# A change to a kernel

A Trainium2 kernel in raw Bass for eight cores. Each change is traced through the code before it is run; then its result is given, and at the end why.

## The inputs

From the reference program:

~~~python
D_MODEL = 1024
BATCH = 8
SEQ = 2048
DEPTH = 2
CHUNK = 64
Q_BLOCK = 128
N_BRANCH = 3
BRANCH_WIDTH = D_MODEL // 2
ATT_HEADS = 4
ATT_QK_DIM = BRANCH_WIDTH // (2 * ATT_HEADS)
ATT_V_DIM = 2 * ATT_QK_DIM
ATT_QK_WIDTH = ATT_HEADS * 2 * ATT_QK_DIM
POOL_GROUPS = 4
POOL_WINDOWS = (2, 4, 8, 16)
POOL_GROUP_DIM = BRANCH_WIDTH // POOL_GROUPS
SGU_GROUPS = 4
SGU_BLOCK = 128
SGU_GROUP_DIM = BRANCH_WIDTH // SGU_GROUPS
IN_SPLIT_SIZES = (ATT_QK_WIDTH, ATT_QK_WIDTH, BRANCH_WIDTH, BRANCH_WIDTH,
                  BRANCH_WIDTH, BRANCH_WIDTH,
                  BRANCH_WIDTH, BRANCH_WIDTH, BRANCH_WIDTH)
IN_WIDTH = sum(IN_SPLIT_SIZES)
NORM_EPS = 1e-6
def setup_inputs(seed: int = 0) -> dict:
    key = jax.random.key(seed)
    ks = jax.random.split(key, 24)
    n = jax.random.normal
    L, D, W = DEPTH, D_MODEL, BRANCH_WIDTH
    return {
        "x": n(ks[0], (BATCH, SEQ, D), jnp.float32),
        "pre_norm_g": 1.0 + 0.05 * n(ks[1], (L, D), jnp.float32),
        "post_norm_g": 1.0 + 0.05 * n(ks[2], (L, D), jnp.float32),
        "w_in": n(ks[3], (L, D, IN_WIDTH), jnp.float32) * D ** -0.5,
        "lambda_q1": 0.1 * n(ks[4], (L, ATT_QK_DIM), jnp.float32),
        "lambda_k1": 0.1 * n(ks[5], (L, ATT_QK_DIM), jnp.float32),
        "lambda_q2": 0.1 * n(ks[6], (L, ATT_QK_DIM), jnp.float32),
        "lambda_k2": 0.1 * n(ks[7], (L, ATT_QK_DIM), jnp.float32),
        "attn_subln_g": 1.0 + 0.05 * n(ks[8], (L, ATT_V_DIM), jnp.float32),
        "pool_w": n(ks[9], (L, POOL_GROUPS, POOL_GROUP_DIM, POOL_GROUP_DIM), jnp.float32) * POOL_GROUP_DIM ** -0.5,
        "pool_b": 0.02 * n(ks[10], (L, POOL_GROUPS, POOL_GROUP_DIM), jnp.float32),
        "pool_scale": 1.0 + 0.1 * n(ks[11], (L, W), jnp.float32),
        "sgu_ln_g": 1.0 + 0.05 * n(ks[12], (L, W), jnp.float32),
        "sgu_ln_b": 0.02 * n(ks[13], (L, W), jnp.float32),
        "sgu_w": n(ks[14], (L, SGU_GROUPS, SGU_BLOCK, SGU_BLOCK), jnp.float32) * SGU_BLOCK ** -0.5,
        "sgu_b": 1.0 + 0.05 * n(ks[15], (L, SGU_GROUPS, SGU_BLOCK), jnp.float32),
        "w_branch": n(ks[16], (L, N_BRANCH, W, D), jnp.float32) * W ** -0.5,
        "w_merge": n(ks[17], (L, D, N_BRANCH * D), jnp.float32) * D ** -0.5,
        "b_merge": 0.02 * n(ks[18], (L, N_BRANCH * D), jnp.float32),
        "w_out": n(ks[19], (L, D, D), jnp.float32) * D ** -0.5,
    }
~~~

## The kernel

This version passes the check below. Parts that the changes do not touch are left out, as marked.

~~~python
import math
import numpy as np
import concourse.bass as bass
import concourse.mybir as mybir
from concourse.bass_utils import run_bass_kernel_spmd
F32 = mybir.dt.float32
BF16 = mybir.dt.bfloat16
AF = mybir.ActivationFunctionType
ALU = mybir.AluOpType
L = 2
T = 2048
D = 1024
NT = 16
EPS = 1e-6
# ... lines 15 to 48 left out
        self.at = {}
    def take(self, key, b):
        self.n[b] += 1
        self.at[key] = (b, self.n[b])
# ... lines 53 to 55 left out
def build():
    nc = bass.Bass("TRN2", target_bir_lowering=False)
    M = Mem()
    def din(name, shape):
        return nc.dram_tensor(name, shape, F32, kind="ExternalInput").ap()
    M.x_d = din("x", [T, D])
    M.w_in_d = din("w_in_p", [L, 128, 8, 4608])
    M.w_c_d = din("w_c", [L, 8, 128, SLOT])
    M.w_out_d = din("w_out_p", [L, 128, 8, 1024])
    M.pool_w_d = din("pool_w_p", [L, 128, 4, 128])
    M.sgu_w_d = din("sgu_wT", [L, 128, 4, 128])
    M.vec_pp_d = din("vec_pp", [128, L * NPP])
    M.pre_g_d = din("pre_g_rep", [128, L, 1024])
    M.post_g_d = din("post_g_rep", [128, L, 1024])
    M.ln_g_d = din("ln_g_rep", [128, L, 512])
    M.ln_b_d = din("ln_b_rep", [128, L, 512])
    M.sgu_b_d = din("sgu_b_rep", [128, L, 512])
    M.lam_d = din("lam_rep", [128, L, 4, 64])
    M.ident_d = din("ident", [128, 128])
    M.rcnt_d = din("rcnt", [128, 4, 16])
    M.mask_a_d = din("mask_a", [128, 128])
    M.mask_b_d = din("mask_b", [128, 64])
    M.y_d = nc.dram_tensor("y", [T, D], F32, kind="ExternalOutput").ap()
    sb = nc.alloc_sbuf_tensor
    M.X = sb("X", [128, NT, D], F32)
# ... lines 81 to 87 stand in the diff
    M.SW = sb("SW", [128, 4, 128], BF16)
    M.RCNT = sb("RCNT", [128, 4, 16], F32)
    M.ST = sb("ST", [128, 64], F32)
    M.ST2 = sb("ST2", [128, 64], F32)
    M.JL = sb("JL", [128, 2, 64], F32)
    M.MA = sb("MA", [128, 128], BF16)
    M.MB = sb("MB", [128, 64], BF16)
    M.NHALF = sb("NHALF", [128, 16], F32)
    M.OR = sb("OR", [128, 2, 4], F32)
    M.OSS = sb("OSS", [128, 4], F32)
# ... lines 98 to 142 stand in the diff
    pe_program(nc, M, S, B, last_use)
    act_program(nc, M, S, B)
    dve_program(nc, M, S, B)
    pool_program(nc, M, S, B, last_use)
    sp_program(nc, M, S, B)
    return nc
def ring_slot(l, kind):
    i = BLOCK_NO[(l, kind)]
    return i % NS, 16 * (i // NS + 1)
def pe_program(nc, M, S, B, last_use):
    pe = nc.tensor
    PS, HT, RING = M.PS, M.HT, M.RING
    seen = {}
    def filled(ins, key):
        b, n = B.at[key]
        ins.then_inc(S.full[b], 1)
    def open_bank(key, b):
        n = B.take(key, b)
        if n > 1:
            pe.wait_ge(S.drained[b], n - 1)
    def wait_drained(key):
        b, n = B.at[key]
        if seen.get(b, 0) < n:
            pe.wait_ge(S.drained[b], n)
            seen[b] = n
    def weights(l, kind):
        s, n = ring_slot(l, kind)
        pe.wait_ge(S.ring[s], n)
        return RING[:, s, :]
    def proj_fm(W, col0, tb, key, b):
        open_bank(key, b)
        for k in range(8):
            ins = pe.matmul(out=PS[:, b, :], lhsT=W[:, k, col0:col0 + 128], rhs=HT[:, k, tb * 512:(tb + 1) * 512],
                            start=(k == 0), stop=(k == 7))
        filled(ins, key)
    def proj_tm(W, t, key, b):
        open_bank(key, b)
        for k in range(8):
            ins = pe.matmul(out=PS[:, b, :], lhsT=HT[:, k, t * 128:(t + 1) * 128], rhs=W[:, k, :],
                            start=(k == 0), stop=(k == 7))
# ... lines 183 to 216 stand in the diff
            if h not in holder:
                holder[h] = k8(weights(l, f"QK{h}"), 256)
            key = ("QK", l, h, u)
            if k == 0:
                open_bank(key, b)
            col0, tb = (u // 4) * 128, u % 4
            ins = pe.matmul(out=PS[:, b, :], lhsT=holder[h][:, k, col0:col0 + 128],
                            rhs=HT[:, k, tb * 512:(tb + 1) * 512], start=(k == 0), stop=(k == 7))
# ... lines 225 to 231 left out
        def te_unit(h, qb):
# ... lines 233 to 236 left out
            for j in range(4):
                ins = pe.transpose(out=PS[:, 7, :].bitcast(BF16)[:, j * 128:(j + 1) * 128], in_=M.ONB[:, n % 2, j, :],
                                   identity=M.IDENT[:])
            filled(ins, key)
        def scores(g):
# ... lines 242 to 244 left out
            wait_drained(("QK", l, h, 4 + kt // 4))
            wait_drained(("QK", l, h, qb))
            if g < 2:
                pe.wait_ge(S.drained[b0], B.n[b0])
            open_bank(("S", l, g), b0 + 1)
            for m in range(2):
                rows = slice(64 * m, 64 * m + 64)
                ins = pe.matmul(out=PS[:, b0 + m, c0:512], lhsT=M.QK[rows, h % 2, 1, kt * 128:(kt + 1) * 128],
                                rhs=M.QK[rows, h % 2, 0, qb * 512 + c0:(qb + 1) * 512],
                                start=True, stop=(r < 0), skip_group_check=True)
            if r >= 0:
                for m in range(2):
                    rows = slice(64 * m, 64 * m + 64)
                    ins = pe.matmul(out=PS[:, b0 + m, c0:c0 + 64], lhsT=M.MA[rows, :], rhs=M.MB[rows, :],
                                    start=False, stop=True, skip_group_check=True)
            filled(ins, ("S", l, g))
        def weighted(g):
            h, qb, kt, r = ITEMS[g]
            wait_drained(("S", l, g))
            for j in range(max(r, 0), 4):
                for m in range(2):
                    b, c = o_place(j, m)
                    first = kt == 0 and c == 0
                    if first:
                        open_bank(("O", l, h, qb, b), b)
                    ins = pe.matmul(out=PS[:, b, c:c + 130], lhsT=M.PTB[:, g % 3, m, j * 128:(j + 1) * 128],
                                    rhs=M.VA[:, kt, h, 0:130], start=first, stop=(r == j), skip_group_check=True)
                    if (r, j, m) in ((1, 1, 0), (2, 2, 1), (3, 3, 1)):
                        filled(ins, ("O", l, h, qb, b))
        for n, (h, u) in enumerate(FIRST_QK):
# ... lines 275 to 281 stand in the diff
            if g + 2 < len(ITEMS):
                scores(g + 2)
            weighted(g)
            for kind, h, n in BACKGROUND[g]:
                if kind == "QK":
                    qk_unit(h, n, 7)
                else:
# ... lines 289 to 291 left out
        pe.wait_ge(S.pw, 16 * (l + 1))
        def pool_mm(ui, rr):
            g, hp = POOL_UNITS[ui]
            pe.wait_ge(S.pl, 8 * l + ui + 1)
            for j in range(2):
# ... lines 297 to 299 left out
                ins = pe.matmul(out=PS[:, b, :], lhsT=M.PW[:, g, :], rhs=M.PL[:, hp, j * 512:(j + 1) * 512],
                                start=True, stop=True)
                filled(ins, key)
        rr = 0
# ... lines 304 to 318 left out
        W = k8(weights(l, "SV"), 512)
# ... lines 320 to 324 left out
        def gc_su(u):
            tb, c = (u % 16) // 4, u % 4
# ... lines 327 to 332 left out
        pe.wait_ge(S.sw, 16 * (l + 1))
        pe.wait_ge(S.swz, l + 1)
        u = 8
        for t in range(NT):
            pe.wait_ge(S.vnb, 16 * l + t + 1)
            open_bank(("MX", l, t), t % 4)
            for g in range(4):
                ins = pe.matmul(out=PS[:, t % 4, g * 128:(g + 1) * 128], lhsT=M.VNB[:, t % 2, g * 128:(g + 1) * 128],
# ... lines 341 to 349 left out
        pe.wait_ge(S.ycp, 16 * (l + 1))
        pe.wait_ge(S.yc, 16 * (l + 1))
        wait_drained(("TE", l, 3, 3))
        Ys = (M.YA, M.YB, M.YC)
        rr = 0
        for hf in range(2):
            for c in range(8):
                W = weights(l, f"C{hf}_{c}")
                for tbl in range(2):
                    tb = 2 * hf + tbl
                    for n in range(3):
# ... lines 361 to 364 left out
                        for k in range(8):
                            ins = pe.matmul(out=PS[:, b, :], lhsT=W[:, (n * 8 + k) * 128:(n * 8 + k + 1) * 128],
                                            rhs=HT[:, k, tb * 512:(tb + 1) * 512], start=(k == 0), stop=(k == 7))
                        filled(ins, key)
                    for n in range(3):
                        b = rr % 8
                        rr += 1
                        key = ("BR", l, hf, c, tbl, n)
                        open_bank(key, b)
                        for k in range(4):
                            o = 3072 + (n * 4 + k) * 128
                            ins = pe.matmul(out=PS[:, b, :], lhsT=W[:, o:o + 128],
# ... lines 377 to 386 stand in the diff
                    key = ("WO", l, t, hc)
                    open_bank(key, b)
                    for k in range(8):
                        ins = pe.matmul(out=PS[:, b, :], lhsT=M.MG[:, k, tl * 128:(tl + 1) * 128], rhs=Wo[hc][:, k, :],
                                        start=(k == 0), stop=(k == 7))
                    filled(ins, key)
            last_use[(l, f"WO{hf}_0")] = ("WO", l, hf * 8 + 7, 0)
            last_use[(l, f"WO{hf}_1")] = ("WO", l, hf * 8 + 7, 1)
def act_program(nc, M, S, B):
    act = nc.scalar
    PS = M.PS
    def wait_full(key):
        b, n = B.at[key]
        act.wait_ge(S.full[b], n)
        return b
    def drain(ins, b):
# ... lines 403 to 440 stand in the diff
            drain(act.activation(out=M.PTB[:, g % 3, :, c0:512], in_=PS[:, b - 1:b + 1, c0:512], func=AF.Exp,
                                 scale=0.125), b)
        act.wait_ge(S.const, 2 * l + 2)
        def pm_out(ui):
            g, hp = POOL_UNITS[ui]
            for j in range(2):
                p = 2 * ui + j
# ... lines 448 to 450 left out
                drain(act.activation(out=M.TMPB[:, j, :], in_=PS[:, b, :], func=AF.Identity, scale=pp(l, 28 + g),
                                     bias=M.ST[:, 10 + g:11 + g]), b)
        for ui, (g, hp) in enumerate(POOL_UNITS):
            for j in range(2):
# ... lines 455 to 458 left out
                ins = act.copy(out=M.PIN[:, hp, c0:c0 + 512], in_=PS[:, b, :])
                if hp == 0 and j == 1:
                    if ui >= 1:
                        act.wait_ge(S.pl, 8 * l + ui)
                    ins = act.copy(out=M.PIN[:, 1, 16:32], in_=PS[:, b, 496:512])
                drain(ins, b)
            for j in range(2):
                tb = 2 * hp + j
                b = wait_full(("GB", l, ui, j))
                drain(act.activation(out=M.YB[:, g, tb * 512:(tb + 1) * 512], in_=PS[:, b, :], func=AF.Silu), b)
# ... lines 469 to 472 left out
        for t in range(NT):
            b = wait_full(("SV", l, t))
            drain(act.activation(out=M.GV[:, t, :], in_=PS[:, b, :], func=AF.Gelu), b)
        def gc_su(u):
            if u < 16:
                tb, c = u // 4, u % 4
                b = wait_full(("GC", l, u))
                drain(act.activation(out=M.YC[:, c, tb * 512:(tb + 1) * 512], in_=PS[:, b, :], func=AF.Silu), b)
            else:
                s = u - 16
                b = wait_full(("SU", l, s))
                if s >= 2:
                    act.wait_ge(S.ycp, 16 * l + s - 1)
                drain(act.activation(out=M.TMPC[:, s % 2, :], in_=PS[:, b, :], func=AF.Gelu), b)
        def norm(t):
            if t > 0:
                act.wait_ge(S.vnb, 16 * l + t)
            act.activation(out=M.VN[:], in_=M.GV[:, t, :], func=AF.Identity, scale=M.ST2[:, t:t + 1],
                           bias=M.ST2[:, 16 + t:17 + t]).then_inc(S.vn, 1)
# ... lines 492 to 494 left out
        act.activation(out=M.ST2[:, 32:48], in_=M.MV[:, :, 1], func=AF.Sqrt, scale=1.0, bias=EPS).then_inc(S.ssq, 1)
# ... lines 496 to 498 left out
        for t in range(NT):
            if t + 1 < NT:
                norm(t + 1)
            for _ in range(2):
                if u < 32:
                    gc_su(u)
# ... lines 505 to 511 stand in the diff
                        if before is not None:
                            pb, pn = B.at[("BR", l) + before + (n,)]
# ... lines 514 to 530 stand in the diff
    steps = [0]
    def wait_full(key):
        b, n = B.at[key]
        dve.wait_ge(S.full[b], n)
        return b
    def wait_drained(key):
        b, n = B.at[key]
        dve.wait_ge(S.drained[b], n)
    def drain(ins, b):
        ins.then_inc(S.drained[b], 1)
    def step(ins):
        ins.then_inc(S.dve, 1)
        steps[0] += 1
    def stepped():
# ... lines 545 to 590 stand in the diff
            drain(dve.tensor_copy(out=M.QK[:, h % 2, u // 4, cs], in_=PS[:, b, :]), b)
        def te_out(h, qb):
            b = wait_full(("TE", l, h, qb))
            ya = M.YA[:, h, qb * 512:(qb + 1) * 512]
            drain(dve.scalar_tensor_tensor(out=ya, in0=PS[:, b, :].bitcast(BF16)[:, 0:512], scalar=ST[:, 9:10], in1=ya,
                                           op0=ALU.mult, op1=ALU.mult), b)
        def o_out(h, qb, b, n):
            wait_full(("O", l, h, qb, b))
            a = 3 * (b - 4)
            drain(dve.tensor_copy(out=M.OS.rearrange("p j m c -> p (j m c)")[:, a * 130:(a + n) * 130],
                                  in_=PS[:, b, 0:n * 130]), b)
        def combine(h, qb, part):
            rs = [M.RS[:, :, m].unsqueeze(2).to_broadcast([128, 4, 128]) for m in range(2)]
            if part == 0:
                for b in range(4, 7):
# ... lines 606 to 612 stand in the diff
            elif part == 3:
                step(dve.tensor_tensor(out=M.OUN[:], in0=M.OUN[:], in1=M.T1[:], op=ALU.add))
            elif part == 4:
                step(dve.tensor_tensor(out=M.T1[:], in0=M.OUN[:], in1=M.OUN[:], op=ALU.mult))
            else:
                dve.tensor_reduce(out=M.OSS[:], in_=M.T1[:], op=ALU.add, axis=mybir.AxisListType.X).then_inc(S.oss, 1)
        def onb(h, qb):
            n = 4 * h + qb
            dve.wait_ge(S.orstd, 16 * l + n + 1)
            if n >= 2:
                wait_full(("TE", l, (n - 2) // 4, (n - 2) % 4))
            dve.tensor_tensor(out=M.ONB[:, n % 2, :, :], in0=M.OUN[:],
                              in1=M.OR[:, 1, :].unsqueeze(2).to_broadcast([128, 4, 128]), op=ALU.mult).then_inc(S.onb, 1)
        for h, u in FIRST_QK:
# ... lines 627 to 633 stand in the diff
                o_out(h, qb, r + 3, 2 if r == 3 else 3)
            for kind, hh, n in BACKGROUND[g]:
                if kind == "QK":
                    qk_out(hh, n)
                else:
                    te_out(hh, n)
            if r == 3:
                block, parts = (h, qb), COMBINE_AT[ITEMS[g + 1][1] if g + 1 < len(ITEMS) else 0]
                at = g
# ... lines 643 to 658 left out
        for ui, (g, hp) in enumerate(POOL_UNITS):
# ... lines 660 to 662 left out
            P = M.PIN[:, hp, :]
# ... lines 664 to 679 left out
            ins = dve.scalar_tensor_tensor(out=M.PL[:, hp, :], in0=src[:, d0:d0 + 1024], scalar=1.0 / w,
# ... lines 681 to 696 left out
        dve.wait_ge(S.ssq, l + 1)
        dve.reciprocal(out=ST2[:, 0:16], in_=ST2[:, 32:48]).then_inc(S.lnc, 1)
        dve.wait_ge(S.lnc, 2 * l + 1)
        dve.scalar_tensor_tensor(out=ST2[:, 16:32], in0=M.MV[:, :, 0], scalar=-1.0, in1=ST2[:, 0:16],
                                 op0=ALU.mult, op1=ALU.mult).then_inc(S.lnc, 1)
        for j in range(3):
            dve.wait_ge(S.lng[j], 16 * (l + 1))
        def norm(t):
            dve.wait_ge(S.vn, 16 * l + t + 1)
            step(dve.tensor_tensor(out=M.VN[:], in0=M.VN[:], in1=M.LNG[:, 0, :], op=ALU.mult))
            if t >= 2:
                wait_full(("MX", l, t - 2))
            stepped()
            dve.tensor_tensor(out=M.VNB[:, t % 2, :], in0=M.VN[:], in1=M.LNG[:, 1, :], op=ALU.add).then_inc(S.vnb, 1)
        norm(0)
        for t in range(NT):
            tb = t // 4
            if t + 1 < NT:
                norm(t + 1)
            b = wait_full(("MX", l, t))
            key = ("MX", l, t)
            drain(dve.tensor_tensor(out=M.GV[:, t, :], in0=PS[:, b, :], in1=M.LNG[:, 2, :], op=ALU.add), b)
            wait_drained(key)
            wait_drained(("GC", l, 4 * tb + 3))
            gated = [s for s in range(4 * tb, 4 * tb + 4) if 4 + s // 2 < t]
            if gated:
                dve.wait_ge(S.ycp, 16 * l + gated[-1] + 1)
            yc = M.YC[:, :, t * 128:(t + 1) * 128]
            dve.tensor_tensor(out=yc, in0=yc, in1=M.GV[:, t, :].rearrange("p (g i) -> p g i", g=4),
                              op=ALU.mult).then_inc(S.yc, 1)
        it = 0
        for hf in range(2):
            for c in range(8):
                for tbl in range(2):
                    done = 32 * l + it
                    for n in range(3):
                        wait_drained(("G", l, hf, c, tbl, n))
                        b = wait_full(("BR", l, hf, c, tbl, n))
                        if n < 2:
                            if done > 0:
# ... lines 737 to 765 stand in the diff
    def wait_drained(key):
        b, n = B.at[key]
        pool.wait_ge(S.drained[b], n)
    def load():
        i = nxt[0]
        if i >= len(BLOCKS):
            return
        nxt[0] += 1
        l, kind = BLOCKS[i]
        slot = M.RING[:, i % NS, :]
        if i >= NS:
            b, n = B.at[last_use[BLOCKS[i - NS]]]
            pool.wait_ge(S.full[b], n)
        if kind in WIN_OFF:
            c0, n = WIN_OFF[kind]
            out = slot[:, 0:8 * n].rearrange("p (k n) -> p k n", k=8)
            src = M.w_in_d[l, :, :, c0:c0 + n]
        elif kind.startswith("C"):
            out = slot
            src = M.w_c_d[l, int(kind.split("_")[1])]
        else:
            hc = int(kind.split("_")[1])
# ... lines 788 to 803 stand in the diff
            b, n = B.at[("MX", l - 1, NT - 1)]
            pool.wait_ge(S.full[b], n)
        pool.dma_start(out=M.PW[:], in_=M.pool_w_d[l]).then_inc(S.pw, 16)
# ... lines 807 to 815 stand in the diff
            pool.wait_ge(S.oss, 16 * l + n + 1)
            pool.tensor_scalar(out=M.OR[:, 0, :], in0=M.OSS[:], scalar1=1.0 / 128, scalar2=EPS, op0=ALU.mult,
                               op1=ALU.add).then_inc(S.oms, 1)
            pool.wait_ge(S.oms, 16 * l + n + 1)
            pool.tensor_tensor(out=M.OR[:, 1, :], in0=M.OR[:, 0, :], in1=M.NHALF[:, 0:4], op=ALU.pow).then_inc(S.orstd, 1)
        for ui in range(9):
# ... lines 822 to 824 left out
            if ui > 0:
                g, hp = POOL_UNITS[ui - 1]
                for j in range(2):
                    cs = slice((2 * hp + j) * 512, (2 * hp + j + 1) * 512)
                    wait_drained(("PM", l, ui - 1, j))
                    pool.tensor_tensor(out=M.YB[:, g, cs], in0=M.YB[:, g, cs], in1=M.TMPB[:, j, :],
                                       op=ALU.mult).then_inc(S.yb, 1)
        load()
        load()
        for s in range(16):
            tb, c = s // 4, s % 4
# ... lines 836 to 838 left out
            if t_hi >= 4 * tb:
                pool.wait_ge(S.yc, 16 * l + t_hi + 1)
            pool.tensor_tensor(out=M.YC[:, c, cs], in0=M.YC[:, c, cs], in1=M.TMPC[:, s % 2, :],
                               op=ALU.mult).then_inc(S.ycp, 1)
        load()
        it = 0
        for hf in range(2):
            for c in range(8):
                for tbl in range(2):
                    wait_drained(("BR", l, hf, c, tbl, 0))
                    wait_drained(("BR", l, hf, c, tbl, 1))
                    pool.tensor_tensor(out=M.M0[:], in0=M.M0[:], in1=M.M1[:], op=ALU.add).then_inc(S.m0, 1)
                    it += 1
                    wait_drained(("BR", l, hf, c, tbl, 2))
                    pool.wait_ge(S.m0, 32 * l + it)
                    if hf == 1 and c == 0 and tbl == 0:
                        b, n = B.at[("WO", l, 7, 1)]
# ... lines 856 to 886 stand in the diff
        sp.dma_start(out=M.y_d[t * 128:(t + 1) * 128, :], in_=M.X[:, t, :]).then_inc(S.out, 16)
    sp.wait_ge(S.out, 16 * NT)
def _prep_weights(inp):
    f = np.float32
    w_in = np.asarray(inp["w_in"], f)
    cols = list(range(1024, 1536)) + list(range(1536, 2048))
# ... lines 893 to 918 left out
    lam = np.stack([np.asarray(inp[k], f) for k in ("lambda_q1", "lambda_k1", "lambda_q2", "lambda_k2")], axis=1)
# ... lines 920 to 937 left out
    B = x.shape[0]
# ... lines 939 to 947 left out
~~~

## The check

Each version is built for the chip and then run in the instruction-level simulator with its race detector on. The run must end, and the outputs must be finite and agree with the reference within bounds. A version can fail by a data race, a semaphore race, a deadlock, NaN or inf, wrong values, a read of memory that it has not written, or a refusal by the build. The simulator fills memory that was never written with NaN and refuses most reads of bytes that still belong to an earlier tile.

## Change 1, to the kernel above

~~~diff
--- before.py
+++ after.py
@@ -81,7 +81,7 @@
     M.HT = sb("HT", [128, 8, T], BF16)
     M.YA = sb("YA", [128, 4, T], BF16)
     M.RING = sb("RING", [128, NS, SLOT], BF16)
-    M.GREP = sb("GREP", [128, D], F32)
+    M.POSTG = sb("POSTG", [128, D], F32)
     M.IDENT = sb("IDENT", [128, 128], BF16)
     M.VPP = sb("VPP", [128, L * NPP], F32)
     M.PW = sb("PW", [128, 4, 128], BF16)
@@ -98,45 +98,51 @@
     M.RS = sb("RS", [128, 4, 2], F32)
     M.PS = nc.alloc_psum_tensor("PS", [128, 8, 512], F32)
     tmp = nc.sbuf_tensor
-    with tmp("LAMV", [128, 4, 64], F32) as M.LAMV, tmp("VA", [128, NT, 4, 130], BF16) as M.VA, \
+    with tmp("PTB", [128, 3, 2, 512], BF16) as M.PTB, tmp("PAD", [128, 2560], F32), \
             tmp("OS", [128, 4, 2, 130], F32) as M.OS, tmp("OUN", [128, 4, 128], F32) as M.OUN, \
-            tmp("T1", [128, 4, 128], F32) as M.T1:
-        with tmp("PTB", [128, 3, 2, 512], BF16) as M.PTB, tmp("QK", [128, 2, 2, T], BF16) as M.QK:
+            tmp("T1", [128, 4, 128], F32) as M.T1, tmp("VA", [128, NT, 4, 130], BF16) as M.VA, \
+            tmp("QK", [128, 2, 2, T], BF16) as M.QK, tmp("ONB", [128, 2, 4, 128], BF16) as M.ONB:
+        pass
+    with tmp("YB", [128, 4, T], BF16) as M.YB, tmp("YC", [128, 4, T], BF16) as M.YC:
+        M.XS = M.YB[:, :, 0:D]
+        with tmp("LAMV", [128, L, 4, 64], F32) as M.LAMV:
             pass
-        with tmp("XS", [128, 2, D], BF16) as M.XS, tmp("JA", [128, D], BF16) as M.JA:
-            pass
-    with tmp("YB", [128, 4, T], BF16) as M.YB, tmp("YC", [128, 4, T], BF16) as M.YC:
         with tmp("PIN", [128, 2, NP], F32) as M.PIN, tmp("WA", [128, NP], F32) as M.WA, \
                 tmp("WB", [128, NP], F32) as M.WB, tmp("PL", [128, 2, 1024], BF16) as M.PL, \
-                tmp("T16", [128, 16], F32) as M.T16, tmp("TMPB", [128, 2, 512], BF16) as M.TMPB, \
-                tmp("ONB", [128, 2, 4, 128], BF16) as M.ONB:
+                tmp("T16", [128, 16], F32) as M.T16, tmp("TMPB", [128, 2, 512], BF16) as M.TMPB:
             pass
         with tmp("LNG", [128, 3, 512], F32) as M.LNG, tmp("GV", [128, NT, 512], BF16) as M.GV, \
                 tmp("TMPC", [128, 2, 512], BF16) as M.TMPC, tmp("VN", [128, 512], F32) as M.VN, \
                 tmp("VNB", [128, 2, 512], BF16) as M.VNB, tmp("BST", [128, NT, 6], F32) as M.BST, \
                 tmp("MV", [128, NT, 2], F32) as M.MV:
             pass
-        with tmp("MG", [128, 8, 1024], BF16) as M.MG, tmp("GT", [128, 3, 512], BF16) as M.GT, \
-                tmp("M0", [128, 512], F32) as M.M0, tmp("M1", [128, 512], F32) as M.M1, \
-                tmp("OT", [128, 2, 512], F32) as M.OT, tmp("JC", [128, 512], BF16) as M.JC:
-            pass
+        with tmp("MG", [128, 8, 1024], BF16) as M.MG, tmp("GT", [128, 3, 512], BF16) as M.GT:
+            with tmp("M0", [128, 512], F32) as M.M0, tmp("M1", [128, 512], F32) as M.M1, \
+                    tmp("PREG", [128, D], F32) as M.PREG:
+                pass
+            with tmp("OT", [128, 2, 512], F32) as M.OT:
+                pass
+        M.JUNK = M.GT.rearrange("p n c -> p (n c)")[:, 0:D]
+    M.XSS, M.PSS, M.XMS, M.XR = M.ST[:, 16:32], M.ST[:, 32:48], M.ST[:, 48:64], M.ST2[:, 48:64]
+    M.PMS, M.PR = M.ST2[:, 0:16], M.ST2[:, 16:32]
     sem = nc.alloc_semaphore
     S = Mem()
     S.vpp, S.rcnt, S.ident, S.mask = sem("vpp_in"), sem("rcnt_in"), sem("ident_in"), sem("mask_in")
-    S.x = [sem(f"x_in{g}") for g in range(4)]
+    S.x = [sem(f"x_in{t}") for t in range(NT)]
     S.ring = [sem(f"ring_in{s}") for s in range(NS)]
-    S.grep, S.pw, S.sw, S.lamv = sem("grep_in"), sem("pw_in"), sem("sw_in"), sem("lamv_in")
+    S.preg, S.postg, S.pw, S.sw, S.lamv = sem("preg_in"), sem("postg_in"), sem("pw_in"), sem("sw_in"), sem("lamv_in")
     S.lng = [sem(f"lng_in{j}") for j in range(3)]
     S.out = sem("y_out")
     S.full = [sem(f"bank_full{b}") for b in range(8)]
     S.drained = [sem(f"bank_drained{b}") for b in range(8)]
-    S.lam_exp, S.ss, S.sq = sem("lam_exp"), sem("x_squares"), sem("x_roots")
-    S.ssq, S.vn, S.pss, S.psq = sem("sgu_roots"), sem("sgu_scaled"), sem("out_squares"), sem("out_roots")
-    S.const, S.lam, S.zero, S.rstd, S.xs = sem("consts_done"), sem("lam_done"), sem("zeros_done"), sem("rstd_done"), sem("xs_done")
+    S.lam_exp, S.ss = sem("lam_exp"), sem("x_squares")
+    S.ssq, S.vn, S.pss = sem("sgu_roots"), sem("sgu_scaled"), sem("out_squares")
+    S.const, S.lam, S.ones, S.xs = sem("consts_done"), sem("lam_done"), sem("ones_done"), sem("xs_done")
     S.dve, S.oss, S.onb, S.pl = sem("dve_step"), sem("o_squares"), sem("onb_done"), sem("pooled")
     S.mv, S.lnc, S.vnb, S.yc = sem("sgu_stats"), sem("sgu_coefs"), sem("vnb_done"), sem("yc_mixed")
-    S.pssum, S.xd, S.swz = sem("out_sums"), sem("x_upper_done"), sem("sw_masked")
+    S.xd, S.swz = sem("x_upper_done"), sem("sw_masked")
     S.nhalf, S.oms, S.orstd = sem("minus_half_set"), sem("o_mean_squares"), sem("o_rstd")
+    S.xms, S.xr, S.pms, S.pr = sem("x_mean_squares"), sem("x_rstd"), sem("out_mean_squares"), sem("out_rstd")
     S.yb, S.ycp, S.m0, S.mg, S.xp = sem("yb_done"), sem("yc_gated"), sem("m0_done"), sem("mg_done"), sem("x_lower_done")
     B = Banks()
     last_use = {}
@@ -183,34 +189,52 @@
         filled(ins, key)
     def k8(W, n):
         return W[:, 0:8 * n].rearrange("p (k n) -> p k n", k=8)
+    def tr(l, t, b):
+        PT = PS[:, b, :].bitcast(BF16).rearrange("p (k n) -> p k n", k=8)
+        pe.wait_ge(S.xs, 16 * l + t + 1)
+        open_bank(("TR", l, t), b)
+        for k in range(8):
+            ins = pe.transpose(out=PT[:, k, :], in_=M.XS[:, t % 4, k * 128:(k + 1) * 128], identity=M.IDENT[:])
+        filled(ins, ("TR", l, t))
     pe.wait_ge(S.ident, 16)
     pe.wait_ge(S.mask, 32)
     for l in range(L):
-        Wv = None
+        held = {}
         def v_tile(t):
-            wait_drained(("TR", l, 4 * (t // 4) + 3))
-            proj_tm(Wv, t, ("V", l, t), 2 + t % 4)
-        for g in range(4):
-            for t in range(4 * g, 4 * g + 4):
-                pb = 6 + t % 2
-                PT = PS[:, pb, :].bitcast(BF16).rearrange("p (k n) -> p k n", k=8)
-                pe.wait_ge(S.xs, 16 * l + t + 1)
-                open_bank(("TR", l, t), pb)
-                for k in range(8):
-                    ins = pe.transpose(out=PT[:, k, :], in_=M.XS[:, t % 2, k * 128:(k + 1) * 128], identity=M.IDENT[:])
-                filled(ins, ("TR", l, t))
-            if g == 1:
-                Wv = k8(weights(l, "V"), 512)
-            if g >= 1:
-                for t in range(4 * g - 4, 4 * g):
+            if t == 0:
+                held["V"] = k8(weights(l, "V"), 512)
+            wait_drained(("TR", l, t))
+            proj_tm(held["V"], t, ("V", l, t), 2 + t % 4)
+        def ga_block(tb):
+            if tb == 0:
+                held["GA"] = k8(weights(l, "GA"), 512)
+            for t in range(4 * tb, 4 * tb + 4):
+                wait_drained(("TR", l, t))
+            for c in range(4):
+                proj_fm(held["GA"], c * 128, tb, ("GA", l, c, tb), c)
+        if l == 0:
+            for tb in range(4):
+                for t in range(4 * tb, 4 * tb + 4):
+                    tr(l, t, 6 + t % 2)
+                for t in range(4 * tb, 4 * tb + 4):
                     v_tile(t)
-        for t in range(12, 16):
-            v_tile(t)
+                if tb == 1:
+                    ga_block(0)
+            for tb in range(1, 4):
+                ga_block(tb)
+        else:
+            for t in range(4):
+                v_tile(t)
+                tr(l, 12 + t, 6 + t % 2)
+            for t in range(4, 8):
+                v_tile(t)
+            ga_block(0)
+            ga_block(1)
+            for t in range(8, 16):
+                v_tile(t)
+            ga_block(2)
+            ga_block(3)
         last_use[(l, "V")] = ("V", l, 15)
-        W = k8(weights(l, "GA"), 512)
-        for c in range(4):
-            for tb in range(4):
-                proj_fm(W, c * 128, tb, ("GA", l, c, tb), 4 + tb)
         last_use[(l, "GA")] = ("GA", l, 3, 3)
         holder = {}
         def qk_matmul(h, u, k, b):
@@ -275,7 +299,7 @@
             qk_unit(h, u, 4 + n)
         for t in range(12, 16):
             wait_drained(("V", l, t))
-        pe.wait_ge(S.zero, l + 1)
+        pe.wait_ge(S.ones, l + 1)
         scores(0)
         scores(1)
         for g in range(len(ITEMS)):
@@ -377,10 +401,17 @@
                                             rhs=Ys[n][:, k, tb * 512:(tb + 1) * 512], start=(k == 0), stop=(k == 3))
                         filled(ins, key)
                 last_use[(l, f"C{hf}_{c}")] = ("BR", l, hf, c, 1, 2)
+                if hf == 1 and l + 1 < L:
+                    tr(l + 1, c, rr % 8)
+                    rr += 1
             Wo = [k8(weights(l, f"WO{hf}_{hc}"), 512) for hc in range(2)]
+            rr += rr % 2
             for tl in range(8):
                 t = hf * 8 + tl
                 pe.wait_ge(S.mg, 32 * l + 16 * hf + 15 + tl // 4)
+                if hf == 1 and l + 1 < L and tl >= 4:
+                    tr(l + 1, t - 4, rr % 8)
+                    rr += 2
                 for hc in range(2):
                     b = rr % 8
                     rr += 1
@@ -403,38 +434,51 @@
         ins.then_inc(S.drained[b], 1)
     def pp(l, j):
         return M.VPP[:, l * NPP + j:l * NPP + j + 1]
-    act.dma_start(out=M.GREP[:], in_=M.pre_g_d[:, 0, :]).then_inc(S.grep, 16)
-    act.dma_start(out=M.LAMV[:], in_=M.lam_d[:, 0]).then_inc(S.lamv, 16)
+    def x_squares(l, t):
+        if l == 0:
+            act.wait_ge(S.x[t], 16)
+        else:
+            act.wait_ge(S.xp, 16 * (l - 1) + t + 1)
+            act.wait_ge(S.xd, 16 * (l - 1) + t + 1)
+        if t >= 4:
+            wait_full(("TR", l, t - 4))
+        act.activation(out=M.XS[:, t % 4, :], in_=M.X[:, t, :], func=AF.Square,
+                       accum_out=M.XSS[:, t:t + 1]).then_inc(S.ss, 1)
+    def tr_out(l, t):
+        b = wait_full(("TR", l, t))
+        PT = PS[:, b, :].bitcast(BF16).rearrange("p (k n) -> p k n", k=8)
+        drain(act.copy(out=M.HT[:, :, t * 128:(t + 1) * 128], in_=PT), b)
+    act.dma_start(out=M.PREG[:], in_=M.pre_g_d[:, 0, :]).then_inc(S.preg, 16)
+    act.dma_start(out=M.LAMV[:], in_=M.lam_d).then_inc(S.lamv, 16)
     act.wait_ge(S.vpp, 16)
+    act.wait_ge(S.lam, 4)
+    act.activation(out=M.ST[:, 4:8], in_=M.ST[:, 0:4], func=AF.Exp).then_inc(S.lam_exp, 1)
     for l in range(L):
-        act.wait_ge(S.lam, 4 * l + 2)
-        act.activation(out=M.ST[:, 2:4], in_=M.ST[:, 0:2], func=AF.Exp).then_inc(S.lam_exp, 1)
-        def stats(g):
-            for t in range(4 * g, 4 * g + 4):
-                if l == 0:
-                    act.wait_ge(S.x[t // 4], 64)
-                else:
-                    act.wait_ge(S.xp, 16 * (l - 1) + t + 1)
-                    act.wait_ge(S.xd, 16 * (l - 1) + t + 1)
-                if t > 4 * g:
-                    act.wait_ge(S.ss, 16 * l + t)
-                act.activation(out=M.JA[:], in_=M.X[:, t, :], func=AF.Square,
-                               accum_out=M.ST2[:, 16 + t:17 + t]).then_inc(S.ss, 1)
-            act.wait_ge(S.ss, 16 * l + 4 * g + 4)
-            act.activation(out=M.ST2[:, 32 + 4 * g:36 + 4 * g], in_=M.ST2[:, 16 + 4 * g:20 + 4 * g],
-                           func=AF.Sqrt, scale=1.0 / D, bias=EPS).then_inc(S.sq, 1)
-        stats(0)
-        for g in range(4):
-            if g + 1 < 4:
-                stats(g + 1)
-            for t in range(4 * g, 4 * g + 4):
-                b = wait_full(("TR", l, t))
-                PT = PS[:, b, :].bitcast(BF16).rearrange("p (k n) -> p k n", k=8)
-                drain(act.copy(out=M.HT[:, :, t * 128:(t + 1) * 128], in_=PT), b)
-        for c in range(4):
-            for tb in range(4):
+        def ga_block(tb):
+            for c in range(4):
                 b = wait_full(("GA", l, c, tb))
                 drain(act.activation(out=M.YA[:, c, tb * 512:(tb + 1) * 512], in_=PS[:, b, :], func=AF.Silu), b)
+        if l == 0:
+            for t in range(8):
+                x_squares(l, t)
+                if t >= 2:
+                    tr_out(l, t - 2)
+            tr_out(l, 6)
+            tr_out(l, 7)
+            ga_block(0)
+            for t in range(8, 16):
+                x_squares(l, t)
+                if t >= 10:
+                    tr_out(l, t - 2)
+            tr_out(l, 14)
+            tr_out(l, 15)
+            for tb in range(1, 4):
+                ga_block(tb)
+        else:
+            for t in range(12, 16):
+                tr_out(l, t)
+            for tb in range(4):
+                ga_block(tb)
         for g, (h, qb, kt, r) in enumerate(ITEMS):
             c0 = 128 * max(r, 0)
             b = wait_full(("S", l, g))
@@ -505,7 +549,11 @@
                     u += 1
         before = None
         for hf in range(2):
+            if hf == 1:
+                act.wait_ge(S.pss, 16 * l + 8)
             for c in range(8):
+                if hf == 1 and l + 1 < L:
+                    x_squares(l + 1, c)
                 for tbl in range(2):
                     for n in range(3):
                         b = wait_full(("G", l, hf, c, tbl, n))
@@ -514,17 +562,26 @@
                             act.wait_ge(S.drained[pb], pn)
                         drain(act.activation(out=M.GT[:, n, :], in_=PS[:, b, :], func=AF.Sigmoid, bias=pp(l, n * 8 + c)), b)
                     before = (hf, c, tbl)
+                if hf == 1 and l + 1 < L:
+                    tr_out(l + 1, c)
+            for n in range(3):
+                pb, pn = B.at[("BR", l) + before + (n,)]
+                act.wait_ge(S.drained[pb], pn)
             for tl in range(8):
                 t = hf * 8 + tl
-                for hc in range(2):
-                    b = wait_full(("WO", l, t, hc))
-                    if hc == 1:
-                        act.wait_ge(S.pss, 32 * l + 2 * t + 1)
-                    act.activation(out=M.JC[:], in_=PS[:, b, :], func=AF.Square,
-                                   accum_out=M.ST[:, 16 + 2 * t + hc:17 + 2 * t + hc]).then_inc(S.pss, 1)
-                act.wait_ge(S.pssum, 16 * l + t + 1)
-                act.activation(out=M.ST2[:, 16 + t:17 + t], in_=M.ST2[:, t:t + 1], func=AF.Sqrt, scale=1.0 / D,
-                               bias=EPS).then_inc(S.psq, 1)
+                b = wait_full(("WO", l, t, 1))
+                if tl > 0:
+                    act.wait_ge(S.pss, 16 * l + t)
+                act.activation(out=M.JUNK, in_=PS[:, b - 1:b + 1, :], func=AF.Square,
+                               accum_out=M.PSS[:, t:t + 1]).then_inc(S.pss, 1)
+                if hf == 1 and l + 1 < L:
+                    if tl >= 2:
+                        x_squares(l + 1, t - 2)
+                    if tl >= 4:
+                        tr_out(l + 1, t - 4)
+            if hf == 1 and l + 1 < L:
+                x_squares(l + 1, 14)
+                x_squares(l + 1, 15)
 def dve_program(nc, M, S, B):
     dve = nc.vector
     PS, ST, ST2 = M.PS, M.ST, M.ST2
@@ -545,46 +602,47 @@
         dve.wait_ge(S.dve, steps[0])
     def pp(l, j, n=1):
         return M.VPP[:, l * NPP + j:l * NPP + j + n]
+    def x_scaled(l, t):
+        dve.wait_ge(S.xr, 16 * l + t + 1)
+        dve.scalar_tensor_tensor(out=M.XS[:, t % 4, :], in0=M.X[:, t, :], scalar=M.XR[:, t:t + 1], in1=M.PREG[:],
+                                 op0=ALU.mult, op1=ALU.mult).then_inc(S.xs, 1)
+    dve.wait_ge(S.lamv, 16)
+    for l in range(L):
+        if l > 0:
+            dve.wait_ge(S.lam, 2 * l)
+        for j in range(2):
+            dve.scalar_tensor_tensor(out=M.JL[:, j, :], in0=M.LAMV[:, l, 2 * j, :], scalar=1.0,
+                                     in1=M.LAMV[:, l, 2 * j + 1, :], op0=ALU.mult, op1=ALU.mult,
+                                     accum_out=ST[:, 2 * l + j:2 * l + j + 1]).then_inc(S.lam, 1)
+    dve.wait_ge(S.lam_exp, 1)
+    dve.tensor_tensor(out=ST[:, 14:16], in0=ST[:, 5:8:2], in1=ST[:, 4:8:2], op=ALU.subtract).then_inc(S.lam, 1)
+    dve.wait_ge(S.lam, 5)
+    for l in range(L):
+        dve.tensor_scalar(out=ST[:, 14 + l:15 + l], in0=ST[:, 14 + l:15 + l], scalar1=-(0.8 - 0.6 * math.exp(-0.3 * l)),
+                          scalar2=None, op0=ALU.add).then_inc(S.lam, 1)
     dve.wait_ge(S.vpp, 16)
     for l in range(L):
         lam_init = 0.8 - 0.6 * math.exp(-0.3 * l)
-        if l > 0:
-            dve.wait_ge(S.xp, 16 * l)
-            dve.wait_ge(S.xd, 16 * l)
+        def v_out(t):
+            b = wait_full(("V", l, t))
+            drain(dve.tensor_copy(out=M.VA[:, t, :, 0:128], in_=PS[:, b, :].rearrange("p (h d) -> p h d", h=4)), b)
+        if l == 0:
+            dve.wait_ge(S.preg, 16)
+            for t in range(8):
+                x_scaled(l, t)
+            for t in range(8):
+                v_out(t)
+            for t in range(8, 16):
+                x_scaled(l, t)
+            for t in range(8, 16):
+                v_out(t)
+        else:
+            for t in range(16):
+                v_out(t)
+        dve.memset(M.VA[:, :, :, 128:130], 1.0).then_inc(S.ones, 1)
         dve.tensor_scalar(out=ST[:, 9:10], in0=pp(l, 32), scalar1=(1.0 - lam_init), scalar2=None,
                           op0=ALU.mult).then_inc(S.const, 1)
         dve.tensor_tensor(out=ST[:, 10:14], in0=pp(l, 24, 4), in1=pp(l, 28, 4), op=ALU.mult).then_inc(S.const, 1)
-        dve.wait_ge(S.lamv, 16 * (l + 1))
-        for j in range(2):
-            dve.scalar_tensor_tensor(out=M.JL[:, j, :], in0=M.LAMV[:, 2 * j, :], scalar=1.0, in1=M.LAMV[:, 2 * j + 1, :],
-                                     op0=ALU.mult, op1=ALU.mult, accum_out=ST[:, j:j + 1]).then_inc(S.lam, 1)
-        dve.wait_ge(S.lam_exp, l + 1)
-        dve.tensor_tensor(out=ST[:, 4:5], in0=ST[:, 3:4], in1=ST[:, 2:3], op=ALU.subtract).then_inc(S.lam, 1)
-        dve.wait_ge(S.lam, 4 * l + 3)
-        dve.tensor_scalar(out=ST[:, 8:9], in0=ST[:, 4:5], scalar1=-lam_init, scalar2=None, op0=ALU.add).then_inc(S.lam, 1)
-        dve.memset(M.VA[:, :, :, 128:130], 1.0).then_inc(S.zero, 1)
-        def recip(g):
-            dve.wait_ge(S.sq, 4 * l + g + 1)
-            dve.reciprocal(out=ST2[:, 48 + 4 * g:52 + 4 * g], in_=ST2[:, 32 + 4 * g:36 + 4 * g]).then_inc(S.rstd, 1)
-        def v_out(t):
-            b = wait_full(("V", l, t))
-            drain(dve.tensor_copy(out=M.VA[:, t, :, 0:128], in_=PS[:, b, :].rearrange("p (h d) -> p h d", h=4)), b)
-        recip(0)
-        dve.wait_ge(S.grep, 16 * (2 * l + 1))
-        for g in range(4):
-            dve.wait_ge(S.rstd, 4 * l + g + 1)
-            for t in range(4 * g, 4 * g + 4):
-                if t >= 2:
-                    wait_full(("TR", l, t - 2))
-                dve.scalar_tensor_tensor(out=M.XS[:, t % 2, :], in0=M.X[:, t, :], scalar=ST2[:, 48 + t:49 + t],
-                                         in1=M.GREP[:], op0=ALU.mult, op1=ALU.mult).then_inc(S.xs, 1)
-            if g + 1 < 4:
-                recip(g + 1)
-            if g >= 1:
-                for t in range(4 * g - 4, 4 * g):
-                    v_out(t)
-        for t in range(12, 16):
-            v_out(t)
         def qk_out(h, u):
             b = wait_full(("QK", l, h, u))
             cs = slice((u % 4) * 512, (u % 4 + 1) * 512)
@@ -606,7 +664,8 @@
                     wait_drained(("O", l, h, qb, b))
                 step(dve.reciprocal(out=M.RS[:], in_=M.OS[:, :, :, 128]))
             elif part == 1:
-                step(dve.tensor_scalar(out=M.RS[:, :, 1], in0=M.RS[:, :, 1], scalar1=ST[:, 8:9], scalar2=None, op0=ALU.mult))
+                step(dve.tensor_scalar(out=M.RS[:, :, 1], in0=M.RS[:, :, 1], scalar1=ST[:, 14 + l:15 + l], scalar2=None,
+                                       op0=ALU.mult))
                 step(dve.tensor_tensor(out=M.OUN[:], in0=M.OS[:, :, 0, 0:128], in1=rs[0], op=ALU.mult))
             elif part == 2:
                 step(dve.tensor_tensor(out=M.T1[:], in0=M.OS[:, :, 1, 0:128], in1=rs[1], op=ALU.mult))
@@ -627,7 +686,7 @@
             qk_out(h, u)
         for tb in range(4):
             wait_drained(("GA", l, 3, tb))
-        dve.wait_ge(S.lam, 4 * l + 4)
+        dve.wait_ge(S.lam, 7)
         block, parts = None, []
         for g, (h, qb, kt, r) in enumerate(ITEMS):
             if r in (1, 2, 3):
@@ -737,29 +796,37 @@
                                 dve.wait_ge(S.mg, done)
                         else:
                             dve.wait_ge(S.m0, done + 1)
+                        if c == 0 and tbl == 0 and n == 0 and 16 * l + 8 * hf > 0:
+                            dve.wait_ge(S.xp, 16 * l + 8 * hf)
+                            dve.wait_ge(S.xd, 16 * l + 8 * hf)
                         drain(dve.tensor_tensor(out=(M.M0, M.M1, M.M1)[n][:], in0=PS[:, b, :], in1=M.GT[:, n, :],
                                                 op=ALU.mult), b)
                     it += 1
-            dve.wait_ge(S.grep, 16 * (2 * l + 2))
+                    if hf == 1 and l + 1 < L and tbl == 0:
+                        if c == 0:
+                            dve.wait_ge(S.preg, 16 * (l + 2))
+                        x_scaled(l + 1, c)
+            dve.wait_ge(S.postg, 16 * (l + 1))
+            dve.wait_ge(S.mg, 32 * l + 16 * hf + 16)
             for tl in range(8):
                 t = hf * 8 + tl
-                dve.wait_ge(S.pss, 32 * l + 2 * t + 2)
-                dve.tensor_tensor(out=ST2[:, t:t + 1], in0=ST[:, 16 + 2 * t:17 + 2 * t], in1=ST[:, 17 + 2 * t:18 + 2 * t],
-                                  op=ALU.add).then_inc(S.pssum, 1)
-                dve.wait_ge(S.psq, 16 * l + t + 1)
-                step(dve.reciprocal(out=ST2[:, 32 + t:33 + t], in_=ST2[:, 16 + t:17 + t]))
-                stepped()
+                dve.wait_ge(S.pr, 16 * l + t + 1)
                 for hc in range(2):
                     b = wait_full(("WO", l, t, hc))
                     if hc == 0 and 16 * l + t > 0:
                         dve.wait_ge(S.xp, 16 * l + t)
                     if hc == 1 and 16 * l + t > 0:
                         dve.wait_ge(S.xd, 16 * l + t)
-                    drain(dve.scalar_tensor_tensor(out=M.OT[:, hc, :], in0=PS[:, b, :], scalar=ST2[:, 32 + t:33 + t],
-                                                   in1=M.GREP[:, hc * 512:(hc + 1) * 512], op0=ALU.mult, op1=ALU.mult), b)
+                    drain(dve.scalar_tensor_tensor(out=M.OT[:, hc, :], in0=PS[:, b, :], scalar=M.PR[:, t:t + 1],
+                                                   in1=M.POSTG[:, hc * 512:(hc + 1) * 512], op0=ALU.mult, op1=ALU.mult), b)
                 wait_drained(("WO", l, t, 1))
                 dve.tensor_tensor(out=M.X[:, t, 512:1024], in0=M.X[:, t, 512:1024], in1=M.OT[:, 1, :],
                                   op=ALU.add).then_inc(S.xd, 1)
+                if hf == 1 and l + 1 < L and tl >= 2:
+                    x_scaled(l + 1, t - 2)
+            if hf == 1 and l + 1 < L:
+                x_scaled(l + 1, 14)
+                x_scaled(l + 1, 15)
 def pool_program(nc, M, S, B, last_use):
     pool = nc.gpsimd
     nxt = [0]
@@ -788,16 +855,31 @@
             out = slot[:, 0:4096].rearrange("p (k n) -> p k n", k=8)
             src = M.w_out_d[l, :, :, hc * 512:(hc + 1) * 512]
         pool.dma_start(out=out, in_=src).then_inc(S.ring[i % NS], 16)
+    def rsqrt(out, mean, sums, t, n, done, then):
+        pool.tensor_scalar(out=mean[:, t:t + 1], in0=sums[:, t:t + 1], scalar1=1.0 / n, scalar2=EPS, op0=ALU.mult,
+                           op1=ALU.add).then_inc(done[0], 1)
+        pool.wait_ge(*done)
+        pool.tensor_tensor(out=out[:, t:t + 1], in0=mean[:, t:t + 1], in1=M.NHALF[:, 0:1], op=ALU.pow).then_inc(then, 1)
+    def x_rstd(l, t):
+        pool.wait_ge(S.ss, 16 * l + t + 1)
+        rsqrt(M.XR, M.XMS, M.XSS, t, D, (S.xms, 16 * l + t + 1), S.xr)
+    def out_rstd(l, t):
+        pool.wait_ge(S.pss, 16 * l + t + 1)
+        rsqrt(M.PR, M.PMS, M.PSS, t, D, (S.pms, 16 * l + t + 1), S.pr)
+    def add_lower(l, t):
+        wait_drained(("WO", l, t, 0))
+        pool.tensor_tensor(out=M.X[:, t, 0:512], in0=M.X[:, t, 0:512], in1=M.OT[:, 0, :], op=ALU.add).then_inc(S.xp, 1)
     pool.dma_start(out=M.IDENT[:], in_=M.ident_d).then_inc(S.ident, 16)
     pool.dma_start(out=M.MA[:], in_=M.mask_a_d).then_inc(S.mask, 16)
     pool.dma_start(out=M.MB[:], in_=M.mask_b_d).then_inc(S.mask, 16)
-    pool.wait_ge(S.x[0], 64)
-    load()
-    for g in range(1, 4):
-        pool.wait_ge(S.x[g], 64)
-    load()
-    load()
+    pool.memset(M.NHALF[:], -0.5).then_inc(S.nhalf, 1)
+    pool.wait_ge(S.nhalf, 1)
     for l in range(L):
+        if l == 0:
+            for t in range(NT):
+                if t in (2, 6, 10):
+                    load()
+                x_rstd(l, t)
         if l > 0:
             b, n = B.at[("PM", l - 1, 7, 1)]
             pool.wait_ge(S.full[b], n)
@@ -807,9 +889,6 @@
         pool.dma_start(out=M.SW[:], in_=M.sgu_w_d[l]).then_inc(S.sw, 16)
         for _ in range(2):
             load()
-        if l == 0:
-            pool.memset(M.NHALF[:], -0.5).then_inc(S.nhalf, 1)
-            pool.wait_ge(S.nhalf, 1)
         for n in range(16):
             if n in (2, 6, 10, 14):
                 load()
@@ -856,31 +935,43 @@
                         pool.wait_ge(S.full[b], n)
                     pool.tensor_tensor(out=M.MG[:, c, tbl * 512:(tbl + 1) * 512], in0=M.M0[:], in1=M.M1[:],
                                        op=ALU.add).then_inc(S.mg, 1)
+                    if hf == 1 and l + 1 < L and tbl == 0:
+                        x_rstd(l + 1, c)
                 load()
             for tl in range(8):
                 t = hf * 8 + tl
-                wait_drained(("WO", l, t, 0))
-                pool.tensor_tensor(out=M.X[:, t, 0:512], in0=M.X[:, t, 0:512], in1=M.OT[:, 0, :],
-                                   op=ALU.add).then_inc(S.xp, 1)
+                if tl > 0:
+                    add_lower(l, t - 1)
+                out_rstd(l, t)
+                if hf == 1 and l + 1 < L and tl >= 2:
+                    x_rstd(l + 1, t - 2)
+            add_lower(l, hf * 8 + 7)
             load()
+            if hf == 1 and l + 1 < L:
+                x_rstd(l + 1, 14)
+                x_rstd(l + 1, 15)
             load()
 def sp_program(nc, M, S, B):
     sp = nc.sync
+    def wait_full(key):
+        b, n = B.at[key]
+        sp.wait_ge(S.full[b], n)
     sp.dma_start(out=M.VPP[:], in_=M.vec_pp_d).then_inc(S.vpp, 16)
+    for t in range(NT):
+        sp.dma_start(out=M.X[:, t, :], in_=M.x_d[t * 128:(t + 1) * 128, :]).then_inc(S.x[t], 16)
     sp.dma_start(out=M.RCNT[:], in_=M.rcnt_d).then_inc(S.rcnt, 16)
-    for t in range(NT):
-        sp.dma_start(out=M.X[:, t, :], in_=M.x_d[t * 128:(t + 1) * 128, :]).then_inc(S.x[t // 4], 16)
+    sp.dma_start(out=M.POSTG[:], in_=M.post_g_d[:, 0, :]).then_inc(S.postg, 16)
     for l in range(L):
-        if l > 0:
-            sp.wait_ge(S.xp, 16 * l)
-            sp.wait_ge(S.xd, 16 * l)
-            sp.dma_start(out=M.GREP[:], in_=M.pre_g_d[:, l, :]).then_inc(S.grep, 16)
-            sp.dma_start(out=M.LAMV[:], in_=M.lam_d[:, l]).then_inc(S.lamv, 16)
-        sp.wait_ge(S.xs, 16 * (l + 1))
-        sp.dma_start(out=M.GREP[:], in_=M.post_g_d[:, l, :]).then_inc(S.grep, 16)
         sp.wait_ge(S.yb, 16 * (l + 1))
         for j, src in enumerate((M.ln_g_d, M.ln_b_d, M.sgu_b_d)):
             sp.dma_start(out=M.LNG[:, j, :], in_=src[:, l, :]).then_inc(S.lng[j], 16)
+        if l + 1 < L:
+            wait_full(("MX", l, NT - 1))
+            sp.wait_ge(S.yc, 16 * (l + 1))
+            sp.wait_ge(S.ycp, 16 * (l + 1))
+            sp.dma_start(out=M.PREG[:], in_=M.pre_g_d[:, l + 1, :]).then_inc(S.preg, 16)
+            sp.wait_ge(S.xd, 16 * (l + 1))
+            sp.dma_start(out=M.POSTG[:], in_=M.post_g_d[:, l + 1, :]).then_inc(S.postg, 16)
     for t in range(NT):
         sp.wait_ge(S.xp, 16 * (L - 1) + t + 1)
         sp.wait_ge(S.xd, 16 * (L - 1) + t + 1)
~~~

### Trace

1. Hunks in order.
 - GREP becomes POSTG.
 - Temporaries are re-laid: PTB, PAD, OS, OUN, T1, VA, QK, ONB, then YB/YC with XS as a view of YB. LAMV holds both layers. OT overlays M0/M1, PREG is new, JUNK views GT.
 - Statistics columns of ST/ST2 are renamed and semaphores change (16 x, preg/postg, ones, xms/xr/pms/pr).
 - PE: `tr`, `v_tile`, `ga_block`. Layer 1's transposes move into layer 0's hf=1. `rr += rr % 2`.
 - ACT: `x_squares`, `tr_out`, one two-bank Square per out tile.
 - DVE: `x_scaled`, lambda for both layers, new waits on xp/xd/mg.
 - Pool: pow-based rstd, `add_lower`.
 - SP: separate PREG and POSTG loads.

2. Bytes from the common base. First group: PTB 0–6144, PAD to 16384, OS to 20544, OUN to 22592, T1 to 24640, VA to 41280, QK to 57664, ONB to 59712. Second: YB 0–16384, YC to 32768, LAMV 32768–34816. LNG group: LNG to 38912, GV to 55296, TMPC to 57344, VN to 59392, VNB to 61440, BST and MV to 61952. MG to 49152, GT to 52224, M0 to 54272, M1 to 56320, PREG to 60416; OT 52224–56320. The old layout also peaked at 61952, so space does not grow here.

3. Does XS overwrite live YB in layer 0's hf=1? XS rows are YB columns 0..1023. BR in hf=1 reads `tb * 512` with tb 2 and 3, columns 1024 up. Columns 0..1023 were read in hf=0, and ACT passes `act.wait_ge(S.pss, 16 * l + 8)` first; that Square waited for WO tile 7, which PE finishes after those BR matmuls. The Trainium skill's TensorE page has matmuls start and complete in program order, so the view is free.

4. HT has the same shape of risk. `tr_out(1, c)` for c=0..7 writes columns 0..1023 while G reads tb 2, 3. Tiles 8..11 are written at tl 4..7, after TR full, thus after every G matmul. Ordered.

5. XS slots: `x_squares` for t>=4 waits for TR t-4 full, then writes slot t%4; DVE's write follows through ss, xms, xr. For t=15 it waits for TR 11. First uses t=0..3 in layer 1 are covered by step 3. PTB shares slots 0 and 1, but is written after ACT's `tr_out` of 12..15.

6. Layer 0 start, run by hand. ACT squares 0..7, copying out t-2. Pool loads V at t=2, GA at t=6, QK0 at t=10. PE: TR 0..3, V 0..3, TR 4..7, V 4..7. V 4 needs bank 2 drained by `v_out(0)`, which DVE reaches after `x_scaled(7)`; that needs ss 8, hence TR 3 full only. Then GA block 0 on banks 0..3 waits for those V drains, ACT drains it before `x_squares(8)`, and DVE's `x_scaled(8)` follows `v_out(7)`. No cycle.

7. hf=1, c in the middle, say 4: ACT squares tile 4 (TR 0 full, xp and xd at 5, all from hf=0). DVE finishes tbl 0's BR drains, Pool adds into MG then does `x_rstd(1,4)`, DVE scales, PE transposes after tbl 1, ACT copies out. Each wait looks back. Bank counts: 13 takes per c in hf=1, and `open_bank` waits for n-1 on whatever bank falls out.

8. WO loop: hf=0 begins at rr=96; hf=1 at 96+16+104=216; both even, and each tr adds 2. So hc 0 is always bank b-1, and `PS[:, b - 1:b + 1, :]` is right. At t=12 PE waits xs(8), from DVE at t=10, from Pool after `out_rstd(10)`, from ACT's `x_squares(8)`, which needs `add_lower(8)` (Pool at t=9). WO 10 and 11 precede. At the end, `x_squares(15)` needs TR 11, issued at t=15 before layer 1 weights. Pool's first final load concerns earlier users. No cycle appears.

9. DVE and Pool at t: Pool does `add_lower(t-1)`, then pr(t); DVE waits pr(t), then xp t. `add_lower(t-1)` needs only DVE's drain at t-1. Closes.

10. OT over M0/M1: before OT, `dve.wait_ge(S.mg, 32 * l + 16 * hf + 16)` covers Pool's last reads. Before M0 next, xp and xd reach 16l+8hf. JUNK over GT: ACT waits for the three last BR drains; the next GT use follows the pss 8 wait, and layer 1's follows through Pool, DVE and PE.

11. PREG reload overlaps TMPC, VN, VNB: `wait_full(("MX", l, NT - 1))`, yc 16 and ycp 16 end all three. DVE waits preg 32. In layer 0 PREG lies on QK/ONB, whose first writes follow QK matmuls, after all TR. POSTG reload waits xd 16, behind DVE's last read; VectorE is strict FIFO by the skill's engine page.

12. Layer 1 VA over MG and YC: V full follows WO and BR on PE. QK over OT: `x_scaled(15)` needs xr after xp 16. LAMV over VA: DVE passes lam 5 before V. PIN now lies on VA; DVE's last O wait ends PE's reads. The moved pad write, if any, is in left-out lines.

13. Lambda: ST 0:4 to exp 4:8, `5:8:2` minus `4:8:2`, minus lam_init per layer: old formula, lam counts 4, 5, 7. XSS, PSS, XMS fill ST 16..63. PMS/PR share SGU columns, whose ACT reads finished before C.

14. Is the Square's out `M.JUNK` [128,1024] against input [128,2,512] legal? Element counts agree, both 1024 per partition, and the skill allows one instruction to read several PSUM banks. Whether the builder wants equal dims is not shown; JUNK stays inside GT's 1536 elements, and accum_out sums 1024.

15. Forecast: no fault is found. The riskiest access is XS over YB, closed by the column split and the pss 8 wait. The differing ranks in step 14 and left-out lines remain the doubt. The change should pass.

Verdict before the run: it passes the check (chance of passing: 79 in 100).

### Result

The version passed the check. It also gave the right result on a Trainium2 chip.

## Why change 1 passed

A near version failed with a data race:

~~~text
RaceCondition: Single-core race (core 0)
WRITE(YB) without proper synchronization with prior op READ(OUN) which is DVE instruction #263, but this WRITE is only synchronized with DVE instructions through #253.
Prior Instruction I-13386 : DVE TensorTensor out=[dt.float32@T1_set:[[512, 128], [1, 512]]] in=[dt.float32@OUN_set:[[512, 128], [1, 512]], dt.float32@OUN_set:[[512, 128], [1, 512]]] op=AluOpType.mult  update:S[dve_step]++1
Current Instruction I-11137 : ACT Activation out=[dt.bfloat16@YB_set+6144:[[8192, 128], [1, 512]]] in=[dt.float32@PS_set+1024:[[4096, 128], [1, 512]], 0, 1, 0] func=ActivationFunctionType.Silu  update:S[bank_drained2]++1
~~~

From that version to this one:

~~~diff
--- before.py
+++ after.py
@@ -99,9 +99,8 @@
     M.PS = nc.alloc_psum_tensor("PS", [128, 8, 512], F32)
     tmp = nc.sbuf_tensor
-    with tmp("PTB", [128, 3, 2, 512], BF16) as M.PTB, tmp("OS", [128, 4, 2, 130], F32) as M.OS, \
-            tmp("OUN", [128, 4, 128], F32) as M.OUN, tmp("T1", [128, 4, 128], F32) as M.T1, \
-            tmp("PAD0", [128, 496], F32), tmp("VA", [128, NT, 4, 130], BF16) as M.VA, \
-            tmp("QK", [128, 2, 2, T], BF16) as M.QK, tmp("PAD1", [128, 1616], F32), \
-            tmp("ONB", [128, 2, 4, 128], BF16) as M.ONB:
+    with tmp("PTB", [128, 3, 2, 512], BF16) as M.PTB, tmp("PAD", [128, 2560], F32), \
+            tmp("OS", [128, 4, 2, 130], F32) as M.OS, tmp("OUN", [128, 4, 128], F32) as M.OUN, \
+            tmp("T1", [128, 4, 128], F32) as M.T1, tmp("VA", [128, NT, 4, 130], BF16) as M.VA, \
+            tmp("QK", [128, 2, 2, T], BF16) as M.QK, tmp("ONB", [128, 2, 4, 128], BF16) as M.ONB:
         pass
     with tmp("YB", [128, 4, T], BF16) as M.YB, tmp("YC", [128, 4, T], BF16) as M.YC:
~~~

The layout could most easily have broken under YB. `tmp("PAD", [128, 2560], F32)` fills bytes 6144–16384, so only PTB shares YB's 0–16384. OS, OUN and T1 (16384–24640) lie under YC instead.

The near version had OS at 6144–10304, OUN at 10304–12352 and T1 at 12352–14400, all inside YB. Its message names the Silu write to `YB_set+6144`, group 3, columns 0–511, which is bytes 12288–13312. That shares 64 bytes with OUN. DVE #263 is the read `in0=M.OUN[:], in1=M.OUN[:]` in `combine`.

ACT's GB drain waits for the GB bank only; the printed S.pl wait applies under `if ui >= 1`. The message says the write was ordered with DVE only through #253. That this was the first pool unit is likely, since POOL_UNITS is not printed. The deciding rule, from the message, is that a write must be ordered after the earlier read of the same bytes.

Now ACT first writes those bytes as YC, in `gc_su`, after pooling. DVE's pooling loop stands after the attention loop (the calls of `combine` are in left-out lines), and ACT has by then waited on S.pl. The kernel before the change kept OUN off YB too, at 21824–23872.

The trace in hindsight. The forecast was right. At least three statements in it are wrong, without harm to the verdict. Step 6 says that `x_scaled(7)` needs "TR 3 full only", but ACT runs `tr_out(4)` before `x_squares(7)`, so TR 4 must be full too; PE issues TR 4 before V 4, so there is still no cycle. Step 1 moves all of layer 1's transposes into layer 0, but tiles 12 to 15 stay in layer 1 (`tr(l, 12 + t, 6 + t % 2)`). Step 7's "all from hf=0" holds for xp and xd only, since layer 1's TR 0 is issued in hf=1 at c=0. Step 2 decided most, since it placed PAD at 6144–16384 and OS, OUN and T1 at 16384–24640. The trace never asked who writes YB or YC over OS, OUN and T1 while DVE still reads them, so the near version's hazard was not closed by argument. Step 12 rested on left-out lines: NP, the PIN writes' waits and the pad write are not printed. Step 6 took the load order V, GA, QK0 from BLOCKS, also unprinted. The pass settles step 14's doubt about `M.JUNK` with a two-bank input, on the simulator and on the chip.

To carry over. When scratch tensors are re-laid under a later tensor, compute byte ranges and, for each overlap, find the wait or explicit drain that orders the new writer after the last reads and writes of the old tensor, on its own engine too.
